# A change to a kernel

A Trainium2 kernel in raw Bass. Each change is traced through the code before it is run; then its result is given, and at the end why.

## The inputs

From the reference program:

~~~python
D_MODEL = 1024
BATCH = 1
SEQ = 256
DEPTH = 1
MEM_LEN = 256
EPS = 1e-6
FOX_HEADS = 8
FOX_HEAD_DIM = 64
FOX_WIDTH = FOX_HEADS * FOX_HEAD_DIM
FOX_BLOCK = 128
FORGET_BIAS_INIT = 3.0
GLA_HEADS = 4
GLA_KEY_DIM = 64
GLA_VAL_DIM = 128
GLA_QK_WIDTH = GLA_HEADS * GLA_KEY_DIM
GLA_V_WIDTH = GLA_HEADS * GLA_VAL_DIM
GLA_GATE_RANK = 16
GLA_GATE_TAU = 16.0
GLA_CHUNK = 64
MIX_WIDTH = FOX_WIDTH + GLA_V_WIDTH
IN_WIDTHS = (FOX_WIDTH, FOX_WIDTH, FOX_WIDTH, FOX_HEADS, GLA_QK_WIDTH, GLA_QK_WIDTH, GLA_V_WIDTH, GLA_V_WIDTH, GLA_GATE_RANK)
IN_PROJ_WIDTH = 3096
X_HEADS = 4
X_HEAD_DIM = 128
X_WIDTH = X_HEADS * X_HEAD_DIM
N_GROUPS = 4
EXPERTS_PER_GROUP = 4
N_EXPERTS = N_GROUPS * EXPERTS_PER_GROUP
TOP_K = 2
D_EXPERT = 512
MOE_BLOCK = 128
RESID_SCALE = 0.5
DEPTH_2 = 2
N_MIXERS = 3
GRID_W = 64
Q_BLOCK = 128
D_FF = 2816
FFN_RES = 0.5
DIFF_HEAD_DIM = 64
DIFF_HEADS = D_MODEL // (2 * DIFF_HEAD_DIM)
ROPE_THETA = 500000.0
ROPE_DIMS = DIFF_HEAD_DIM // 4
NA_WIN_H = 8
def setup_inputs(seed=0):
    out = dict(first_inputs(seed))
    for name, value in second_inputs(seed + 1).items():
        if name != "x":
            out[name + "_2"] = value
    return out
def setup_inputs(seed=0):
    import zlib
    import numpy as np
    out = dict(_drawn_inputs(seed))
    spreads = {}
    factors = {'mem_norm': 5.818,
     'b_alpha': 3.219,
     'fox_out_gain': 2.744,
     'gla_out_gain': 4.023,
     'cross_norm': 8.0,
     'moe_norm': 2.809,
     'b_router_group': 4.709,
     'b_router_expert': 4.803,
     'na_rpb_2': 2.717}
    for name, (base, spread) in spreads.items():
        noise = np.random.default_rng([zlib.crc32(name.encode()), seed]).standard_normal(out[name].shape)
        drawn = base * np.exp(spread * noise) if base else spread * noise
        out[name] = jnp.asarray(drawn.astype(out[name].dtype))
    for name, factor in factors.items():
        out[name] = (out[name] * factor).astype(out[name].dtype)
    return out
~~~

## The kernel

This version passes the check below. Parts that the changes do not touch are left out, as marked.

~~~python
from contextlib import ExitStack
import numpy as np
import concourse.bass as bass
from concourse import mybir
F32 = mybir.dt.float32
F32R = mybir.dt.float32r
U8 = mybir.dt.uint8
I32 = mybir.dt.int32
U32 = mybir.dt.uint32
ALU = mybir.AluOpType
ACT = mybir.ActivationFunctionType
AX = mybir.AxisListType
P = 128
S = 256
NT = S // P
D = 1024
KD = D // P
EPS = 1e-6
NEG = -1e30
LOWEST = -3e38
CHUNK = 2048
RAW = 6
SPLIT = 3
LO_V = 1280
# ... lines 25 to 30 stand in the diff
          ("moe", 3 * MOE_GROUPS), ("ffn1_0", 3 * FF_GROUPS), ("diff_in", 12), ("diff_out", 4),
          ("ffn2_0", 3 * FF_GROUPS), ("ffn1_1", 3 * FF_GROUPS), ("na_in", 12), ("na_out", 4),
          ("ffn2_1", 3 * FF_GROUPS)]
START, _n = {}, 0
for _name, _count in PHASES:
    START[_name] = _n
# ... lines 37 to 41 left out
TURN_BANKS = {name: 2 if name == "cross_y" else 4 for name in TURNS}
TURN_BASE = {name: sum(TURN_BANKS[x] for x in TURNS[:i]) for i, name in enumerate(TURNS)}
NORMS = ["mix", "mem", "cross", "moe", "final", "ffn1_0", "ffn1_0_p", "diff", "diff_p", "ffn2_0",
         "ffn2_0_p", "ffn1_1", "ffn1_1_p", "na", "na_p", "ffn2_1", "ffn2_1_p"]
NORM_AT = {name: i for i, name in enumerate(NORMS)}
NORM_FACTOR = {"ffn1_0_p": 0.5, "ffn2_0_p": 0.5, "ffn1_1_p": 0.5, "ffn2_1_p": 0.5}
# ... lines 48 to 54 stand in the diff
PROJ_AT = {name: i for i, name in enumerate(PROJ)}
PROJ_CHUNK = {}
for _i, _name in enumerate(PROJ):
# ... lines 58 to 69 left out
QKT0 = {"gla": 0, "fox": 1, "cross": 3, "diff": 5, "na": 9}
# ... lines 71 to 77 stand in the diff
    c[:, C_IDENT:C_IDENT + P] = s == t
    c[:, C_IOTA:C_IOTA + 4] = np.arange(4)
# ... lines 80 to 89 left out
    c[:, C_CAUSAL + P:C_CAUSAL + 2 * P] = np.where(t > s, NEG, 0.0)
# ... lines 91 to 96 stand in the diff
        m[:, l] = (s // (2 * h) == t // (2 * h)) & (s % (2 * h) < h) & (t % (2 * h) >= h)
    m[:, LEVELS] = s == t
    return c, m.reshape(P, (LEVELS + 1) * P).view(np.int32)
def two_blocks(nc, a, out):
    with ExitStack() as ctx:
        def sb(name, shape, dt=F32):
            return ctx.enter_context(nc.sbuf_tensor("sb_" + name, shape, dt))
        def sem(name):
            return ctx.enter_context(nc.semaphore(name))
        raw = sb("raw", [P, RAW, CHUNK])
        w_hi = sb("w_hi", [P, SPLIT, CHUNK], F32R)
        w_lo = sb("w_lo", [P, SPLIT, CHUNK], F32R)
        x = sb("x", [P, NT, D])
        x_hi = sb("x_hi", [P, NT, KD, P], F32R)
        x_lo = sb("x_lo", [P, NT, KD, P], F32R)
        y = sb("y", [P, NT, D])
        h_hi = sb("h_hi", [P, 2, 2, S], F32R)
        h_lo = sb("h_lo", [P, 2, 2, S], F32R)
        fb = sb("fb", [P, 2048])
# ... lines 116 to 119 left out
        rstd = sb("rstd", [P, len(NORMS), NT])
# ... lines 121 to 123 left out
        hrstd = sb("hrstd", [P, 16])
        negmax = sb("negmax", [P, 3, 2])
# ... lines 126 to 132 stand in the diff
        neghalf = const[:, C_NEGHALF:C_NEGHALF + 16]
        rope = const[:, C_ROPE:C_ROPE + 32].rearrange("p (t c j) -> p t c j", t=NT, c=2)
        silu = fb[:, 0:1024].rearrange("p (r t f) -> p r t f", r=2, t=NT)
        hid = fb[:, 1024:2048].rearrange("p (r t f) -> p r t f", r=2, t=NT)
        junk = fb[:, 0:D]
        def region(at, n):
            return arena[:, at:at + n]
# ... lines 140 to 157 left out
        tri, ones = mixc[:, 0:P], mixc[:, P:2 * P]
# ... lines 159 to 161 left out
        zeros = sb("zeros", [P, 512], mybir.dt.bfloat16)
# ... lines 163 to 178 left out
        xqT = region(6144, 1024).rearrange("p (f s) -> p f s", f=4)
# ... lines 180 to 185 stand in the diff
        q2T = region(2560, 2048).rearrange("p (f s) -> p f s", f=8)
# ... lines 187 to 193 left out
        namask = mask_words[:, 0:64].bitcast(F32)
        raw_landed = [sem(f"raw_landed{i}") for i in range(RAW)]
        hi_done, lo_v_done, lo_p_done = sem("hi_done"), sem("lo_v_done"), sem("lo_p_done")
        weights_used = sem("weights_used")
        x_landed, const_landed, mixw_landed, mem_landed = (
            sem("x_landed"), sem("const_landed"), sem("mixw_landed"), sem("mem_landed"))
        router_landed, diffw_landed = sem("router_landed"), sem("diffw_landed")
        nab_landed, namask_landed = sem("nab_landed"), sem("namask_landed")
# ... lines 202 to 206 left out
        gu_t0, silu_done, hid_done = sem("gu_t0"), sem("silu_done"), sem("hid_done")
        hid_turned, hid_hi, hid_lo = sem("hid_turned"), sem("hid_hi"), sem("hid_lo")
        sum_t0, resid_done = sem("sum_t0"), sem("resid_done")
# ... lines 210 to 212 left out
        pv_done, pv_taken = sem("pv_done"), sem("pv_taken")
        head_sums, head_rstd = sem("head_sums"), sem("head_rstd")
        logits_done, logits_out = sem("logits_done"), sem("logits_out")
        ga_turned, ga_out, alpha_done, alpha_out = (
            sem("ga_turned"), sem("ga_out"), sem("alpha_done"), sem("alpha_out"))
        logits_in, logsig_abs, logsig_ln, logsig_done = sem("logits_in"), sem("logsig_abs"), sem("logsig_ln"), sem("logsig_done")
        decay_done, gb_out, suffix_out, ct_out = (
            sem("decay_done"), sem("gb_out"), sem("suffix_out"), sem("ct_out"))
        ks_ready, u_done, state_ready, qb_ready, expb_ready = (
            sem("ks_ready"), sem("u_done"), sem("state_ready"), sem("qb_ready"), sem("expb_ready"))
        diff_ready, decay_exp, z_ready, level_done, level_out = (
# ... lines 224 to 229 stand in the diff
        dve_chain, act_chain, pool_chain = sem("dve_chain"), sem("act_chain"), sem("pool_chain")
# ... lines 231 to 247 left out
        FFN = {"moe": MOE_GROUPS, "ffn1_0": FF_GROUPS, "ffn2_0": FF_GROUPS, "ffn1_1": FF_GROUPS,
# ... lines 249 to 281 left out
        def shifted(value, it, per):
            return value if it is None else it * per + value
# ... lines 284 to 307 left out
                def step(n, g, it=None):
                    load(n, gate_up(name, g + 1, 0, it), it)
                    load(n + 1, gate_up(name, g + 1, 4, it), it)
                    load(n + 2, down(name, g, it), it)
# ... lines 312 to 344 left out
        def _(pe):
            def products(bank, xh, xl, wh, wl, first, last):
                pe.matmul(bank, xh, wh, start=first, stop=False)
                pe.matmul(bank, xh, wl, start=False, stop=False)
                return pe.matmul(bank, xl, wh, start=False, stop=last)
            def weights(n, it=None):
                pe.wait_ge(lo_v_done, shifted(n + 1, it, 6))
                pe.wait_ge(lo_p_done, shifted(n + 1, it, 6))
# ... lines 353 to 397 left out
            def swiglu(name):
# ... lines 399 to 412 left out
                def turn_hidden(g, it=None):
                    par = (gu0 + g) % 2
                    pe.wait_ge(hid_done, shifted(NT * (gu0 + g + 1), it, 2 * NT))
                    for f in range(2):
                        for t in range(NT):
                            last = pe.transpose(psum[:, 2 * par, f * S + t * P:f * S + t * P + P],
                                                hid[:, par, t, f * P:f * P + P], ident)
                    last.then_inc(hid_turned, 1)
                def down_sum(n, g, it=None, first=False, final=False):
# ... lines 422 to 424 left out
                    for t in range(NT):
                        for f in range(2):
                            for half in range(2):
                                c = slice(1024 * f + 512 * half, 1024 * f + 512 * half + 512)
                                bank = psum[:, 4 + 2 * t + half, :]
                                hh, hl = (h[:, par, f, t * P:t * P + P] for h in (h_hi, h_lo))
# ... lines 431 to 438 left out
                def step(n, g, it=None, first=False):
                    gate_up_half(n, g + 1, 0, it)
                    turn_hidden(g, it)
                    gate_up_half(n + 1, g + 1, 1, it)
                    down_sum(n + 2, g, it, first)
# ... lines 444 to 447 left out
                with pe.Fori(0, (groups - 1) // 2) as it:
                    step(base + 2, 0, it)
                    step(base + 5, 1, it)
                if groups % 2 == 0:
# ... lines 452 to 457 stand in the diff
                        c = 2 * (QKT0[name] + b) + i
# ... lines 459 to 651 left out
            input_ready("cross_y")
# ... lines 653 to 663 stand in the diff
            turn("diff")
# ... lines 665 to 729 left out
        def _(act):
            ahead, gains, squares = [0], [0], [0]
            def hi(n, it=None):
                act.wait_ge(raw_landed[n % RAW], shifted(32 * (n // RAW + 1), it, 32))
                if n >= SPLIT:
                    act.wait_ge(weights_used, shifted(n - SPLIT + 1, it, 6))
                act.activation(w_hi[:, n % SPLIT, :], raw[:, n % RAW, :], ACT.Copy).then_inc(hi_done, 1)
            def split_through(n):
                while ahead[0] <= min(n, CHUNKS - 1):
                    hi(ahead[0])
                    ahead[0] += 1
# ... lines 741 to 805 left out
            def residual_squares(name, count):
                for t in range(NT):
                    act.wait_ge(resid_done, count + t + 1)
                    square(name, t, x[:, t, :])
            def norm_turn_resid(name, count):
                for t in range(NT):
                    act.wait_ge(resid_done, count + t + 1)
# ... lines 813 to 815 left out
            def swiglu(name):
                base, groups, gu0 = START[name], FFN[name], GU0[name]
                def gated(n, g, it=None):
# ... lines 819 to 825 stand in the diff
                                       scale=rstd[:, NORM_AT[name], t:t + 1]).then_inc(silu_done, 1)
                def take_hidden(g, it=None):
                    par = (gu0 + g) % 2
                    act.wait_ge(hid_turned, shifted(gu0 + g + 1, it, 2))
                    act.activation(h_hi[:, par, :, :], psum[:, 2 * par, :].rearrange("p (f s) -> p f s", f=2),
                                   ACT.Copy).then_inc(hid_hi, 1)
# ... lines 832 to 834 left out
                def step(n, g, it=None):
                    split(n + 2, it)
                    take_hidden(g, it)
                    split(n + 3, it)
                    gated(n, g + 1, it)
                    split(n + 4, it)
                split_through(base + 3)
                act.wait_ge(rstd_ready, NORM_AT[name] + 1)
                gated(base, 0)
                peel = name == "ffn2_1"
                with act.Fori(0, (groups - 1) // 2 - peel) as it:
                    step(base + 2, 0, it)
                    step(base + 5, 1, it)
                for g in range((groups - 1) // 2 * 2 - 2 * peel, groups - 1):
# ... lines 849 to 854 stand in the diff
            act.dma_start(bias_g[:, 0:8], row(a["b_forget"][0], 8)).then_inc(mixw_landed, 16)
            act.dma_start(bias_g[:, 8:264], row(a["b_alpha"][0], 256)).then_inc(mixw_landed, 16)
            act.dma_start(w_alpha[0:16, :], a["w_alpha_up"][0]).then_inc(mixw_landed, 16)
            act.dma_start(mixc, a["consts"][:, C_TRI:C_CAUSAL + 2 * P]).then_inc(mixw_landed, 16)
# ... lines 859 to 895 left out
            act.wait_ge(turned, TURN_BASE["mix_y"] + 4)
# ... lines 897 to 902 stand in the diff
            split_through(START["mix_out"] + 5)
# ... lines 904 to 911 left out
            take_turns("cross_y")
# ... lines 913 to 931 stand in the diff
            square_sum("ffn1_0_p", "ffn1_0")
# ... lines 933 to 957 left out
        def _(dve):
            ahead, chained, resid = [0], [0], [0]
            def lo(n, it=None):
                dve.wait_ge(hi_done, shifted(n + 1, it, 6))
                dve.tensor_tensor(w_lo[:, n % SPLIT, 0:LO_V], raw[:, n % RAW, 0:LO_V],
                                  w_hi[:, n % SPLIT, 0:LO_V].bitcast(F32), ALU.subtract).then_inc(lo_v_done, 1)
            def split_through(n):
                while ahead[0] <= min(n, CHUNKS - 1):
                    lo(ahead[0])
                    ahead[0] += 1
            def link(ins):
                chained[0] += 1
                ins.then_inc(dve_chain, 1)
                dve.wait_ge(dve_chain, chained[0])
# ... lines 972 to 1118 left out
            def swiglu(name):
# ... lines 1120 to 1131 left out
                def take_hidden(g, it=None):
                    par = (gu0 + g) % 2
                    dve.wait_ge(hid_hi, shifted(gu0 + g + 1, it, 2))
                    dve.tensor_tensor(h_lo[:, par, :, :], psum[:, 2 * par, :].rearrange("p (f s) -> p f s", f=2),
                                      h_hi[:, par, :, :].bitcast(F32), ALU.subtract).then_inc(hid_lo, 1)
# ... lines 1137 to 1139 left out
                def step(n, g, it=None):
                    split(n + 2, it)
                    take_hidden(g, it)
                    split(n + 3, it)
                    hidden(g + 1, it)
                    split(n + 4, it)
# ... lines 1146 to 1148 left out
                with dve.Fori(0, (groups - 1) // 2 - peel) as it:
                    step(base + 2, 0, it)
                    step(base + 5, 1, it)
                for g in range((groups - 1) // 2 * 2 - 2 * peel, groups - 1):
# ... lines 1153 to 1158 stand in the diff
            take_turns("mix")
            split_through(2)
# ... lines 1161 to 1166 left out
            dve.sem_inc(logits_out, 1)
# ... lines 1168 to 1261 left out
            dve.sem_inc(turn_src, 2)
            take_turns("cross_y")
            residual("cross_out")
            scaled("moe", x)
# ... lines 1266 to 1273 stand in the diff
                                              b_router, ALU.mult, ALU.add))
# ... lines 1275 to 1288 stand in the diff
                link(dve.max(top, e8))
# ... lines 1290 to 1309 stand in the diff
            for t in range(NT):
                dve.scalar_tensor_tensor(x[:, t, :], x[:, t, :], rstd[:, i, t:t + 1], gain[:, i % 2, :], ALU.mult,
                                         ALU.mult).then_inc(resid_done, 1)
                resid[0] += 1
            dve.wait_ge(resid_done, resid[0])
            dve.sem_inc(gain_used, 1)
# ... lines 1316 to 1384 left out
            def lo(n, it=None):
                pool.wait_ge(hi_done, shifted(n + 1, it, 6))
                pool.tensor_tensor(w_lo[:, n % SPLIT, LO_V:CHUNK], raw[:, n % RAW, LO_V:CHUNK],
                                   w_hi[:, n % SPLIT, LO_V:CHUNK].bitcast(F32), ALU.subtract).then_inc(lo_p_done, 1)
            def split_through(n):
                while ahead[0] <= min(n, CHUNKS - 1):
                    lo(ahead[0])
                    ahead[0] += 1
            def link(ins):
                chained[0] += 1
                ins.then_inc(pool_chain, 1)
                pool.wait_ge(pool_chain, chained[0])
# ... lines 1397 to 1491 left out
    consts, masks = shape_constants()
# ... lines 1493 to 1502 left out
~~~

## The check

Each version is built for the chip and then run in the instruction-level simulator with its race detector on. The run must end, and the outputs must be finite and agree with the reference within bounds. A version can fail by a data race, a semaphore race, a deadlock, NaN or inf, wrong values, a read of memory that it has not written, or a refusal by the build. The simulator fills memory that was never written with NaN and refuses most reads of bytes that still belong to an earlier tile. The race detector takes semaphore waits and drains, with what follows from them, as order. Queue order serves between TensorE's matmuls and transposes, except in the row-tile case below; on another engine it does not order a compute instruction's write after an earlier compute instruction's read, whatever the distance. It also counts as data races, when nothing orders them, two engines on one PSUM bank and 32-partition quadrant, reads included; two matmuls from different row tiles of one tiling mode into one bank and quadrant; and two Pool instructions in which different Q7 cores both read or both write the same 16 partitions, the cores being counted from each operand's start partition. A wait on an engine's compute instruction covers its earlier compute instructions. Most reads of SBUF or PSUM bytes last written under another tensor's name are refused, padding included.

## Change 1, to the kernel above

~~~diff
--- before.py
+++ after.py
@@ -25,6 +25,7 @@
 GROUP = 256
 FF_GROUPS = 2816 // GROUP
 MOE_GROUPS = 16 * 512 // GROUP
+WINDOWS = 4
 GLA_C = 64
 LEVELS = 6
 PHASES = [("mix_in", 12), ("mix_out", 4), ("mem_kv", 4), ("cross_q", 2), ("cross_out", 2),
@@ -48,7 +49,7 @@
 SCORE_SCALE = {"mix": 64 ** -0.5, "cross": 128 ** -0.5, "diff": 64 ** -0.5, "na": 64 ** -0.5}
 SCALED = list(SCORE_SCALE)
 MIX_LOADS = 9
-SUMS = ["mix_out", "cross_out", "moe", "ffn1_0", "diff_out", "ffn2_0", "ffn1_1", "na_out", "ffn2_1"]
+SUMS = ["mix_out", "cross_out", "ffn1_0", "diff_out", "ffn2_0", "ffn1_1", "na_out", "ffn2_1"]
 SUM_AT = {name: i for i, name in enumerate(SUMS)}
 PROJ = ["gg", "gqk", "gv", "fq", "fk", "fv", "xk", "xv", "xq", "dq0", "dq1", "dk0", "dk1", "dv0",
         "dv1", "nq0", "nq1", "nk0", "nk1", "nv0", "nv1"]
@@ -71,7 +72,7 @@
 HEADNORMS = ["gla", "fox", "diff"]
 C_IDENT, C_IOTA, C_NEGHALF, C_ROPE = 0, 128, 132, 148
 C_TRI, C_ONES, C_CUM, C_SUF, C_CAUSAL = 180, 308, 436, 564, 692
-C_NAMASK, C_END = 948, 1012
+C_NAMASK, C_SLOT, C_END = 948, 1012, 1140
 def shape_constants():
     c = np.zeros((P, C_END), np.float32)
     s, t = np.arange(P)[:, None], np.arange(P)[None, :]
@@ -91,6 +92,7 @@
     q, k = np.arange(64)[:, None], np.arange(64)[None, :]
     left = np.clip(q - 8, 0, 48)
     c[:, C_NAMASK:C_NAMASK + 64] = np.tile(np.where((k >= left) & (k < left + 16), 0.0, NEG), (2, 1))
+    c[:, C_SLOT:C_SLOT + P] = 1 + np.arange(P)
     m = np.zeros((P, LEVELS + 1, P), np.uint8)
     for l in range(LEVELS):
         h = 1 << l
@@ -126,7 +128,7 @@
         rows = sb("rows", [P, 44, 2])
         rrow = sb("rrow", [P, 8])
         rheads = sb("rheads", [P, 8])
-        gates = sb("gates", [P, NT, 16])
+        gates = sb("gates", [P, NT, 17])
         psum = ctx.enter_context(nc.psum_tensor("psum", [P, 8, 512], F32))
         ident = const[:, C_IDENT:C_IDENT + P]
         iota4 = const[:, C_IOTA:C_IOTA + 4]
@@ -180,6 +182,19 @@
         w_router = region(10000, 160).rearrange("p (k c) -> p k c", k=KD)
         b_router = region(10160, 20)
         rt = region(10192, 512).rearrange("p (t c) -> p t c", t=NT)
+        slots = region(10704, P)
+        pick = region(0, 1024).rearrange("p (w t s) -> p w t s", w=WINDOWS, t=NT)
+        pickT = region(1024, 1024).rearrange("p (w t s) -> p w t s", w=WINDOWS, t=NT)
+        slot_y = region(2048, 1024)
+        slotv = region(3072, 17 * WINDOWS).rearrange("p (w c) -> p w c", w=WINDOWS)
+        over_slotv = region(3140, 17)
+        over_pick = region(3200, 256).rearrange("p (t s) -> p t s", t=NT)
+        over_pickT = region(3456, 256).rearrange("p (t s) -> p t s", t=NT)
+        over_x = region(3712, 1024).rearrange("p (k s) -> p k s", k=KD)
+        over_w = region(4736, 4096)
+        over_silu, over_hidT, over_hid = fb[:, 0:512], fb[:, 512:1024], fb[:, 1024:1536]
+        is_over = rt[0:1, 0, 139:140].bitcast(I32)
+        over_group = rt[0:1, 0, 128:129].bitcast(I32)
         q2 = region(0, 2048).rearrange("p (t c) -> p t c", t=NT)
         probs_2 = region(0, 1536).rearrange("p (r m k) -> p r m k", r=3, m=2)
         probsT_2 = region(1536, 1024).rearrange("p (r c) -> p r c", r=2)
@@ -224,6 +239,17 @@
             sem("level_diff"), sem("level_exp"), sem("z_ready"), sem("level_done"), sem("level_out"))
         at_zero, gla_o_done, gla_o_out = sem("at_zero"), sem("gla_o_done"), sem("gla_o_out")
         route_exp, route_in, gates_ready = sem("route_exp"), sem("route_in"), sem("gates_ready")
+        hot_ready, ranked, pick_ready, pick_turned, pickT_out = (
+            sem("hot_ready"), sem("ranked"), sem("pick_ready"), sem("pick_turned"), sem("pickT_out"))
+        slotv_done, slotv_out = sem("slotv_done"), sem("slotv_out")
+        gathered, gathered_hi, gathered_lo = sem("gathered"), sem("gathered_hi"), sem("gathered_lo")
+        slot_y_out, scattered, scatter_taken = sem("slot_y_out"), sem("scattered"), sem("scatter_taken")
+        over_known, over_in, over_taken, over_landed = (
+            sem("over_known"), sem("over_in"), sem("over_taken"), sem("over_landed"))
+        over_gate, over_up, over_silued, over_hidden = (
+            sem("over_gate"), sem("over_up"), sem("over_silued"), sem("over_hidden"))
+        over_turned, over_hidT_out, over_down = sem("over_turned"), sem("over_hidT_out"), sem("over_down")
+        over_y_out, over_scattered, over_added = sem("over_y_out"), sem("over_scattered"), sem("over_added")
         rope_done, lam_sum, lam_exp = sem("rope_done"), sem("lam_sum"), sem("lam_exp")
         nab_ready, zeros_ready = sem("nab_ready"), sem("zeros_ready")
         out_ready, out_landed = sem("out_ready"), sem("out_landed")
@@ -452,6 +478,144 @@
                     step(base + 3 * groups - 4, groups - 2)
                 turn_hidden(groups - 1)
                 down_sum(base + 3 * groups - 1, groups - 1, final=True)
+            def experts():
+                base = START["moe"]
+                def gather(w):
+                    pe.wait_ge(pick_ready, NT * (w + 1))
+                    if w >= 2:
+                        pe.wait_ge(scatter_taken, NT * (w - 2) + 1)
+                    for kk in range(2):
+                        for k in range(4):
+                            f = slice((4 * kk + k) * P, (4 * kk + k) * P + P)
+                            for t in range(NT):
+                                last = pe.matmul(psum[:, 2 + kk, k * P:k * P + P], y[:, t, f], pick[:, w, t, :],
+                                                 start=t == 0, stop=t == NT - 1)
+                        last.then_inc(gathered, 1)
+                def scatter(w):
+                    pe.wait_ge(slot_y_out, w + 1)
+                    for t in range(NT):
+                        for half in range(2):
+                            bank = 2 + half if t == 0 else 4 + 2 * (w % 2) + half
+                            last = pe.matmul(psum[:, bank, :], pickT[:, w, t, :], slot_y[:, 512 * half:512 * half + 512],
+                                             start=True, stop=True)
+                        last.then_inc(scattered, 1)
+                def gate_up_half(n, w, g, half, it=None):
+                    weights(n, it)
+                    if half == 0 and g % 8 == 0:
+                        pe.wait_ge(gathered_lo, 2 * w + 2)
+                    for k in range(4):
+                        c = slice(512 * k, 512 * k + 512)
+                        last = products(psum[:, g % 2, :], x_hi[:, w % 2, 4 * half + k, :],
+                                        x_lo[:, w % 2, 4 * half + k, :], w_hi[:, n % SPLIT, c],
+                                        w_lo[:, n % SPLIT, c], half == 0 and k == 0, half == 1 and k == 3)
+                    last.then_inc(weights_used, 1)
+                def turn_hidden(g, it=None):
+                    pe.wait_ge(hid_done, shifted(NT * (g + 1), it, 2 * NT))
+                    for f in range(2):
+                        last = pe.transpose(psum[:, g % 2, f * P:f * P + P], hid[:, g % 2, 0, f * P:f * P + P], ident)
+                    last.then_inc(hid_turned, 1)
+                def down_sum(n, w, g, it=None):
+                    weights(n, it)
+                    pe.wait_ge(hid_lo, shifted(g + 1, it, 2))
+                    for f in range(2):
+                        for half in range(2):
+                            c = slice(1024 * f + 512 * half, 1024 * f + 512 * half + 512)
+                            bank = psum[:, 4 + 2 * (w % 2) + half, :]
+                            hh, hl = (h[:, g % 2, f, 0:P] for h in (h_hi, h_lo))
+                            pe.matmul(bank, hh, w_hi[:, n % SPLIT, c], start=False, stop=False, skip_group_check=True)
+                            pe.matmul(bank, hh, w_lo[:, n % SPLIT, c], start=False, stop=False, skip_group_check=True)
+                            last = pe.matmul(bank, hl, w_hi[:, n % SPLIT, c], start=False, stop=False, skip_group_check=True)
+                    last.then_inc(weights_used, 1)
+                def step(w, g, it=None, between=None):
+                    n, w_next = base + 2 + 3 * g, (g + 1) // 8
+                    gate_up_half(n, w_next, g + 1, 0, it)
+                    if between is not None:
+                        between()
+                    turn_hidden(g, it)
+                    gate_up_half(n + 1, w_next, g + 1, 1, it)
+                    down_sum(n + 2, w, g, it)
+                pe.wait_ge(hot_ready, 1)
+                hot0, hot1 = rt[:, 0, 56:60], rt[:, 1, 56:60]
+                pe.matmul(psum[:, 5, 0:4], tri, hot0, start=True, stop=True)
+                pe.matmul(psum[:, 5, 8:12], ones, hot0, start=True, stop=False)
+                pe.matmul(psum[:, 5, 8:12], tri, hot1, start=False, stop=True)
+                pe.matmul(psum[:, 5, 16:20], ones, hot0, start=True, stop=False)
+                pe.matmul(psum[:, 5, 16:20], ones, hot1, start=False, stop=True).then_inc(ranked, 1)
+                gather(0)
+                pe.wait_ge(pick_ready, NT * WINDOWS)
+                for w in range(WINDOWS):
+                    for t in range(NT):
+                        last = pe.transpose(psum[:, 6 + w // 2, (w % 2) * 256 + t * P:(w % 2) * 256 + t * P + P],
+                                            pick[:, w, t, :], ident)
+                last.then_inc(pick_turned, 1)
+                gate_up_half(base, 0, 0, 0)
+                gate_up_half(base + 1, 0, 0, 1)
+                pe.wait_ge(gates_ready, 1)
+                for w in range(WINDOWS):
+                    for t in range(NT):
+                        last = pe.matmul(psum[:, 5, 32 + 32 * w:32 + 32 * w + 17], pick[:, w, t, :], gates[:, t, :],
+                                         start=t == 0, stop=t == NT - 1)
+                last.then_inc(slotv_done, 1)
+                pe.wait_ge(slotv_out, 1)
+                pe.wait_ge(pickT_out, 1)
+                for w in range(WINDOWS):
+                    if w >= 2:
+                        pe.wait_ge(scatter_taken, NT * (w - 1))
+                    for b in range(2):
+                        pe.matmul(psum[:, 4 + 2 * (w % 2) + b, :], zeros[:, 0:P], zeros[:, :], start=True, stop=False,
+                                  skip_group_check=True)
+                    with pe.Fori(0, 3) as it:
+                        step(w, 8 * w, it)
+                        step(w, 8 * w + 1, it)
+                    if w:
+                        scatter(w - 1)
+                    step(w, 8 * w + 6, None, (lambda: gather(w + 1)) if w < WINDOWS - 1 else None)
+                    if w < WINDOWS - 1:
+                        step(w, 8 * w + 7)
+                turn_hidden(8 * WINDOWS - 1)
+                down_sum(base + 24 * WINDOWS - 1, WINDOWS - 1, 8 * WINDOWS - 1)
+                scatter(WINDOWS - 1)
+                pe.wait_ge(over_known, 1)
+                with pe.If(pe.value_load(is_over, min_val=0, max_val=1) > 0):
+                    pe.wait_ge(scatter_taken, NT * WINDOWS)
+                    for k in range(KD):
+                        for t in range(NT):
+                            pe.matmul(psum[:, k // 4, (k % 4) * P:(k % 4) * P + P], y[:, t, k * P:k * P + P],
+                                      over_pick[:, t, :], start=t == 0, stop=t == NT - 1)
+                    for t in range(NT):
+                        pe.transpose(psum[:, 2, t * P:t * P + P], over_pick[:, t, :], ident)
+                    for t in range(NT):
+                        last = pe.matmul(psum[:, 3, 0:17], over_pick[:, t, :], gates[:, t, :], start=t == 0, stop=t == NT - 1)
+                    last.then_inc(over_in, 1)
+                    pe.wait_ge(over_taken, 1)
+                    for b in (4, 5):
+                        last = pe.matmul(psum[:, b, :], zeros[:, 0:P], zeros[:, :], start=True, stop=False, skip_group_check=True)
+                    last.then_inc(over_down, 1)
+                    with pe.Fori(0, 4) as it:
+                        for which, done in enumerate((over_gate, over_up)):
+                            pe.wait_ge(over_landed, it * 48 + (16 + 16 * which))
+                            for k in range(KD):
+                                last = pe.matmul(psum[:, which, :], over_x[:, k, :], over_w[:, 512 * k:512 * k + 512],
+                                                 start=k == 0, stop=k == KD - 1)
+                            last.then_inc(done, 1)
+                        pe.wait_ge(over_hidden, it + 1)
+                        for f in range(4):
+                            last = pe.transpose(psum[:, 2, f * P:f * P + P], over_hid[:, f * P:f * P + P], ident)
+                        last.then_inc(over_turned, 1)
+                        pe.wait_ge(over_landed, it * 48 + 48)
+                        pe.wait_ge(over_hidT_out, it + 1)
+                        for f in range(4):
+                            for half in range(2):
+                                c = slice(1024 * f + 512 * half, 1024 * f + 512 * half + 512)
+                                last = pe.matmul(psum[:, 4 + half, :], over_hidT[:, f * P:f * P + P], over_w[:, c],
+                                                 start=False, stop=False, skip_group_check=True)
+                        last.then_inc(over_down, 1)
+                    pe.wait_ge(over_y_out, 1)
+                    for t in range(NT):
+                        for half in range(2):
+                            last = pe.matmul(psum[:, 2 * t + half, :], over_pickT[:, t, :],
+                                             slot_y[:, 512 * half:512 * half + 512], start=True, stop=True)
+                    last.then_inc(over_scattered, 1)
             def qk_turn(name, q, k):
                 for b in range(QKT_BANKS[name]):
                     for i, src in enumerate((q, k)):
@@ -653,11 +817,11 @@
             out_projection("cross_out")
             turn("moe")
             input_ready("moe")
-            pe.wait_ge(router_landed, 16 * 4)
+            pe.wait_ge(router_landed, 16 * 5)
             pe.wait_ge(zeros_ready, 1)
             small(4, w_router, 20)
             pe.wait_ge(logits_out, 2)
-            swiglu("moe")
+            experts()
             turn("ffn1_0")
             input_ready("ffn1_0")
             swiglu("ffn1_0")
@@ -819,7 +983,7 @@
                     par = (gu0 + g) % 2
                     for t in range(NT):
                         if t == 0:
-                            act.wait_ge(gu_t0, shifted(gu0 + g + 1, it, 2))
+                            act.wait_ge(gu_t0, shifted(gu0 - MOE_GROUPS + g + 1, it, 2))
                         else:
                             act.wait_ge(weights_used, shifted(n + 2, it, 6))
                         act.activation(silu[:, par, t, :], psum[:, 2 * par + t, 0:GROUP], ACT.Silu,
@@ -849,6 +1013,77 @@
                     step(base + 2 + 3 * g, g)
                 ahead[0] = base + 3 * groups + 1
                 take_hidden(groups - 1)
+            def experts():
+                base = START["moe"]
+                def take_gather(w):
+                    for kk in range(2):
+                        act.wait_ge(gathered, 2 * w + kk + 1)
+                        act.activation(x_hi[:, w % 2, 4 * kk:4 * kk + 4, :],
+                                       psum[:, 2 + kk, :].rearrange("p (k c) -> p k c", k=4), ACT.Copy).then_inc(gathered_hi, 1)
+                def gated(n, w, g, it=None):
+                    act.wait_ge(weights_used, shifted(n + 2, it, 6))
+                    act.activation(silu[:, g % 2, 0, :], psum[:, g % 2, 0:GROUP], ACT.Silu,
+                                   scale=slotv[:, w, 16:17]).then_inc(silu_done, NT)
+                def take_hidden(g, it=None):
+                    act.wait_ge(hid_turned, shifted(g + 1, it, 2))
+                    act.activation(h_hi[:, g % 2, :, 0:P], psum[:, g % 2, 0:2 * P].rearrange("p (f s) -> p f s", f=2),
+                                   ACT.Copy).then_inc(hid_hi, 1)
+                def step(g, it=None, between=None):
+                    n = base + 2 + 3 * g
+                    hi(n + 2, it)
+                    if between is not None:
+                        between()
+                    take_hidden(g, it)
+                    hi(n + 3, it)
+                    gated(n, (g + 1) // 8, g + 1, it)
+                    hi(n + 4, it)
+                def take_slot_y(w):
+                    act.wait_ge(weights_used, base + 24 * (w + 1) + (2 if w < WINDOWS - 1 else 0))
+                    if w:
+                        act.wait_ge(scattered, NT * w)
+                    act.activation(slot_y, psum[:, 4 + 2 * (w % 2):6 + 2 * (w % 2), :].rearrange("p b c -> p (b c)"),
+                                   ACT.Copy).then_inc(slot_y_out, 1)
+                for t in range(NT):
+                    act.wait_ge(route_in, t + 1)
+                    act.activation(rt[:, t, 80:84], rt[:, t, 24:28], ACT.Exp, bias=rt[:, t, 64:65],
+                                   accum_out=rt[:, t, 65:66]).then_inc(route_exp, 1)
+                take_gather(0)
+                act.wait_ge(pick_turned, 1)
+                act.activation(pickT.rearrange("p w t s -> p (w t s)"), psum[:, 6:8, :].rearrange("p b c -> p (b c)"),
+                               ACT.Copy).then_inc(pickT_out, 1)
+                for t in range(NT):
+                    act.wait_ge(route_in, NT + t + 1)
+                    act.activation(rt[:, t, 67:68], rt[:, t, 66:67], ACT.Exp).then_inc(route_exp, 1)
+                split_through(base + 3)
+                act.wait_ge(slotv_out, 1)
+                gated(base, 0, 0)
+                for w in range(WINDOWS):
+                    with act.Fori(0, 3) as it:
+                        step(8 * w, it)
+                        step(8 * w + 1, it)
+                    step(8 * w + 6, None, (lambda: take_gather(w + 1)) if w < WINDOWS - 1 else None)
+                    if w < WINDOWS - 1:
+                        step(8 * w + 7)
+                        take_slot_y(w)
+                ahead[0] = base + 24 * WINDOWS + 1
+                take_hidden(8 * WINDOWS - 1)
+                split_through(base + 24 * WINDOWS + 1)
+                take_slot_y(WINDOWS - 1)
+                act.wait_ge(over_known, 1)
+                with act.If(act.value_load(is_over, min_val=0, max_val=1) > 0):
+                    group = act.value_load(over_group, min_val=0, max_val=WINDOWS - 1)
+                    with act.Fori(0, 4) as it:
+                        e = bass.ds(group * 4 + it, 1)
+                        act.wait_ge(over_down, it + 1)
+                        act.dma_start(over_w.rearrange("p (k c) -> p k c", k=KD),
+                                      a["w_expert_gate"][0][e].rearrange("e (k p) c -> p (e k) c", p=P)).then_inc(over_landed, 16)
+                        act.wait_ge(over_gate, it + 1)
+                        act.dma_start(over_w.rearrange("p (k c) -> p k c", k=KD),
+                                      a["w_expert_up"][0][e].rearrange("e (k p) c -> p (e k) c", p=P)).then_inc(over_landed, 16)
+                        act.activation(over_silu, psum[:, 0, :], ACT.Silu, scale=over_slotv[:, 16:17]).then_inc(over_silued, 1)
+                        act.wait_ge(over_up, it + 1)
+                        act.dma_start(over_w.rearrange("p (k c) -> p k c", k=4),
+                                      a["w_expert_down"][0][e].rearrange("e (k p) c -> p (e k) c", p=P)).then_inc(over_landed, 16)
             load_gains(1)
             act.dma_start(w_small[:, :, 0:8], w_in[:, 1536:1544].rearrange("(k p) c -> p k c", p=P)).then_inc(mixw_landed, 16)
             act.dma_start(w_small[:, :, 8:24], w_in[:, 3080:3096].rearrange("(k p) c -> p k c", p=P)).then_inc(mixw_landed, 16)
@@ -897,6 +1132,7 @@
             act.dma_start(mem[:, :, :], a["mem"][0].rearrange("(t p) c -> p t c", p=P)).then_inc(mem_landed, 16)
             act.dma_start(w_router[:, :, 0:4], a["w_router_group"][0].rearrange("(k p) c -> p k c", p=P)).then_inc(router_landed, 16)
             act.dma_start(w_router[:, :, 4:20], a["w_router_expert"][0].rearrange("(k p) c -> p k c", p=P)).then_inc(router_landed, 16)
+            act.dma_start(slots, a["consts"][:, C_SLOT:C_END]).then_inc(router_landed, 16)
             act.dma_start(b_router[:, 0:4], row(a["b_router_group"][0], 4)).then_inc(router_landed, 16)
             act.dma_start(b_router[:, 4:20], row(a["b_router_expert"][0], 16)).then_inc(router_landed, 16)
             take_turns("mix_y")
@@ -913,19 +1149,13 @@
             split_through(START["cross_out"] + 3)
             norm_turn_resid("moe", NT)
             split_through(START["moe"] + 2)
-            for t in range(NT):
-                g8, top, sc = rt[:, t, 24:32], rt[:, t, 40:48], rt[:, t, 64:80]
-                act.wait_ge(route_in, 2 * t + 1)
-                act.activation(rt[:, t, 80:84], g8[:, 0:4], ACT.Exp, bias=sc[:, 0:1], accum_out=sc[:, 1:2]).then_inc(route_exp, 1)
-                act.wait_ge(route_in, 2 * t + 2)
-                act.activation(sc[:, 3:4], sc[:, 2:3], ACT.Exp).then_inc(route_exp, 1)
-            swiglu("moe")
+            experts()
             split_through(START["moe"] + 3 * MOE_GROUPS + 1)
             residual_squares("final", 2 * NT)
             norm_turn_resid("ffn1_0", 3 * NT)
             act.dma_start(subln, row(a["diff_subln_2"][0], P)).then_inc(diffw_landed, 16)
             act.dma_start(lamv, row(a["diff_lambda_2"][0].rearrange("a b -> (a b)"), 256)).then_inc(diffw_landed, 16)
-            act.dma_start(namask, a["consts"][:, C_NAMASK:C_END]).then_inc(namask_landed, 16)
+            act.dma_start(namask, a["consts"][:, C_NAMASK:C_SLOT]).then_inc(namask_landed, 16)
             act.wait_ge(lam_sum, 1)
             act.activation(lams[:, 2:4], lams[:, 0:2], ACT.Exp).then_inc(lam_exp, 1)
             swiglu("ffn1_0")
@@ -1153,6 +1383,93 @@
                     step(base + 2 + 3 * g, g)
                 ahead[0] = base + 3 * groups + 1
                 take_hidden(groups - 1)
+            def take_gather(w):
+                for kk in range(2):
+                    dve.wait_ge(gathered_hi, 2 * w + kk + 1)
+                    part = (slice(None), w % 2, slice(4 * kk, 4 * kk + 4), slice(None))
+                    dve.tensor_tensor(x_lo[part], psum[:, 2 + kk, :].rearrange("p (k c) -> p k c", k=4),
+                                      x_hi[part].bitcast(F32), ALU.subtract).then_inc(gathered_lo, 1)
+            def experts():
+                base = START["moe"]
+                def hidden(w, g, it=None):
+                    e = bass.ds(it + (g % 8) // 2, 1) if it is not None else slice((g % 8) // 2, (g % 8) // 2 + 1)
+                    by_group = slotv[:, w, 4 * w:4 * w + 4]
+                    dve.wait_ge(silu_done, shifted(NT * (g + 1), it, 2 * NT))
+                    dve.scalar_tensor_tensor(hid[:, g % 2, 0, :], psum[:, g % 2, GROUP:2 * GROUP], by_group[:, e],
+                                             silu[:, g % 2, 0, :], ALU.mult, ALU.mult).then_inc(hid_done, NT)
+                def take_hidden(g, it=None):
+                    dve.wait_ge(hid_hi, shifted(g + 1, it, 2))
+                    dve.tensor_tensor(h_lo[:, g % 2, :, 0:P], psum[:, g % 2, 0:2 * P].rearrange("p (f s) -> p f s", f=2),
+                                      h_hi[:, g % 2, :, 0:P].bitcast(F32), ALU.subtract).then_inc(hid_lo, 1)
+                def step(g, it=None, between=None):
+                    n = base + 2 + 3 * g
+                    lo(n + 2, it)
+                    if between is not None:
+                        between()
+                    take_hidden(g, it)
+                    lo(n + 3, it)
+                    hidden((g + 1) // 8, g + 1, it)
+                    lo(n + 4, it)
+                def take_scatter(w):
+                    if w:
+                        dve.wait_ge(scatter_taken, NT * w)
+                    for t in range(NT):
+                        dve.wait_ge(scattered, NT * w + t + 1)
+                        banks = psum[:, 2:4, :] if t == 0 else psum[:, 4 + 2 * (w % 2):6 + 2 * (w % 2), :]
+                        x_ = x[:, t, :].rearrange("p (b c) -> p b c", b=2)
+                        dve.tensor_tensor(x_, x_, banks, ALU.add).then_inc(scatter_taken, 1)
+                split_through(base + 3)
+                dve.wait_ge(slotv_done, 1)
+                dve.tensor_copy(slotv, psum[:, 5, 32:160].rearrange("p (w c) -> p w c", w=WINDOWS)[:, :, 0:17]).then_inc(slotv_out, 1)
+                dve.wait_ge(slotv_out, 1)
+                hidden(0, 0)
+                for t in range(NT):
+                    link(dve.tensor_scalar(rt[:, t, 105:106], rt[:, t, 104:105], -128.0, None, ALU.add))
+                    dve.tensor_scalar(over_pick[:, t, :], slots, rt[:, t, 105:106], None, ALU.is_equal)
+                v = rt[:, 0, :]
+                link(dve.max(v[:, 120:128], v[:, 112:120]))
+                link(dve.max_index(v[:, 128:136].bitcast(U32), v[:, 120:128], v[:, 112:120]))
+                link(dve.tensor_scalar(v[:, 138:139], v[:, 120:121], P + 0.5, None, ALU.is_gt))
+                dve.tensor_copy(v[:, 139:140].bitcast(I32), v[:, 138:139]).then_inc(over_known, 1)
+                for w in range(WINDOWS):
+                    with dve.Fori(0, 3) as it:
+                        step(8 * w, it)
+                        step(8 * w + 1, it)
+                    if w:
+                        take_scatter(w - 1)
+                    step(8 * w + 6, None, (lambda: take_gather(w + 1)) if w < WINDOWS - 1 else None)
+                    if w < WINDOWS - 1:
+                        step(8 * w + 7)
+                ahead[0] = base + 24 * WINDOWS + 1
+                take_hidden(8 * WINDOWS - 1)
+                split_through(base + 24 * WINDOWS + 1)
+                take_scatter(WINDOWS - 1)
+                dve.wait_ge(over_known, 1)
+                with dve.If(dve.value_load(is_over, min_val=0, max_val=1) > 0):
+                    group = dve.value_load(over_group, min_val=0, max_val=WINDOWS - 1)
+                    dve.wait_ge(scatter_taken, NT * WINDOWS)
+                    dve.wait_ge(over_in, 1)
+                    dve.tensor_copy(over_x.rearrange("p k s -> p (k s)"), psum[:, 0:2, :].rearrange("p b c -> p (b c)"))
+                    dve.tensor_copy(over_pickT.rearrange("p t s -> p (t s)"), psum[:, 2, 0:256])
+                    dve.tensor_copy(over_slotv, psum[:, 3, 0:17]).then_inc(over_taken, 1)
+                    dve.wait_ge(over_taken, 1)
+                    with dve.Fori(0, 4) as it:
+                        dve.wait_ge(over_silued, it + 1)
+                        dve.wait_ge(over_up, it + 1)
+                        dve.scalar_tensor_tensor(over_hid, psum[:, 1, :], over_slotv[:, bass.ds(group * 4 + it, 1)],
+                                                 over_silu, ALU.mult, ALU.mult).then_inc(over_hidden, 1)
+                        dve.wait_ge(over_turned, it + 1)
+                        dve.tensor_copy(over_hidT, psum[:, 2, :]).then_inc(over_hidT_out, 1)
+                    dve.wait_ge(over_down, 5)
+                    dve.tensor_copy(slot_y, psum[:, 4:6, :].rearrange("p b c -> p (b c)")).then_inc(over_y_out, 1)
+                    dve.wait_ge(over_scattered, 1)
+                    for t in range(NT):
+                        dve.tensor_tensor(x[:, t, :], x[:, t, :], psum[:, 2 * t:2 * t + 2, :].rearrange("p b c -> p (b c)"),
+                                          ALU.add).then_inc(over_added, 1)
+                    dve.wait_ge(over_added, NT)
+                dve.wait_ge(scatter_taken, NT * WINDOWS)
+                dve.sem_inc(resid_done, NT)
+                resid[0] += NT
             dve.wait_ge(x_landed, 16)
             dve.wait_ge(const_landed, 16)
             scaled("mix", x)
@@ -1266,8 +1583,9 @@
             take_turns("moe")
             split_through(START["moe"] + 2)
             dve.wait_ge(logits_done, 2)
-            dve.wait_ge(router_landed, 16 * 4)
+            dve.wait_ge(router_landed, 16 * 5)
             dve.wait_ge(rstd_ready, NORM_AT["moe"] + 1)
+            dve.memset(rt[:, 0, 112:120], NEG)
             link(dve.memset(rt[:, :, 24:40], NEG))
             for t in range(NT):
                 link(dve.scalar_tensor_tensor(rt[:, t, 0:20], psum[:, 4, t * 64:t * 64 + 20], rstd[:, NORM_AT["moe"], t:t + 1],
@@ -1275,14 +1593,29 @@
             dve.sem_inc(logits_out, 1)
             for t in range(NT):
                 v = rt[:, t, :]
-                g8, e8, top, idx, sc = v[:, 24:32], v[:, 32:40], v[:, 40:48], v[:, 48:56].bitcast(U32), v[:, 64:80]
-                hot, pick = v[:, 56:60], v[:, 84:92]
+                g8, top, idx, sc = v[:, 24:32], v[:, 40:48], v[:, 48:56].bitcast(U32), v[:, 64:80]
                 link(dve.tensor_copy(g8[:, 0:4], v[:, 0:4]))
                 link(dve.max(top, g8))
                 link(dve.max_index(idx, top, g8))
                 dve.tensor_scalar(sc[:, 0:1], top[:, 0:1], -1.0, None, ALU.mult).then_inc(route_in, 1)
                 link(dve.tensor_copy(sc[:, 4:5], idx[:, 0:1]))
-                link(dve.tensor_scalar(hot, iota4, sc[:, 4:5], None, ALU.is_equal))
+                link(dve.tensor_scalar(v[:, 56:60], iota4, sc[:, 4:5], None, ALU.is_equal))
+            dve.sem_inc(hot_ready, 1)
+            dve.wait_ge(ranked, 1)
+            for t in range(NT):
+                v = rt[:, t, :]
+                link(dve.tensor_tensor(v[:, 96:100], psum[:, 5, 8 * t:8 * t + 4], v[:, 56:60], ALU.mult))
+                link(dve.tensor_reduce(v[:, 104:105], v[:, 96:100], AX.X, ALU.add))
+            dve.tensor_copy(rt[:, 0, 112:116], psum[:, 5, 16:20])
+            for w in range(WINDOWS):
+                for t in range(NT):
+                    dve.tensor_scalar(pick[:, w, t, :], slots, rt[:, t, 104:105], rt[:, t, 56 + w:57 + w],
+                                      ALU.is_equal, ALU.mult).then_inc(pick_ready, 1)
+            take_gather(0)
+            for t in range(NT):
+                v = rt[:, t, :]
+                e8, top, idx, sc = v[:, 32:40], v[:, 40:48], v[:, 48:56].bitcast(U32), v[:, 64:80]
+                hot, two = v[:, 56:60], v[:, 84:92]
                 link(dve.tensor_scalar(e8[:, 0:4], v[:, 4:8], hot[:, 0:1], None, ALU.mult))
                 for g in range(1, 4):
                     link(dve.scalar_tensor_tensor(e8[:, 0:4], v[:, 4 + 4 * g:8 + 4 * g], hot[:, g:g + 1], e8[:, 0:4], ALU.mult, ALU.add))
@@ -1290,20 +1623,20 @@
                 link(dve.max_index(idx, top, e8))
                 dve.tensor_tensor(sc[:, 2:3], top[:, 1:2], top[:, 0:1], ALU.subtract).then_inc(route_in, 1)
                 link(dve.tensor_copy(sc[:, 4:6], idx[:, 0:2]))
-                dve.wait_ge(route_exp, 2 * t + 2)
+                dve.wait_ge(route_exp, NT + t + 1)
                 link(dve.tensor_scalar(sc[:, 6:7], sc[:, 3:4], 1.0, None, ALU.add))
                 link(dve.tensor_tensor(sc[:, 6:7], sc[:, 6:7], sc[:, 1:2], ALU.mult))
                 link(dve.reciprocal(sc[:, 7:8], sc[:, 6:7]))
                 link(dve.tensor_tensor(sc[:, 7:8], sc[:, 7:8], rstd[:, NORM_AT["moe"], t:t + 1], ALU.mult))
                 link(dve.tensor_tensor(sc[:, 8:9], sc[:, 7:8], sc[:, 3:4], ALU.mult))
-                dve.tensor_scalar(pick[:, 0:4], iota4, sc[:, 4:5], sc[:, 7:8], ALU.is_equal, ALU.mult)
-                link(dve.tensor_scalar(pick[:, 4:8], iota4, sc[:, 5:6], sc[:, 8:9], ALU.is_equal, ALU.mult))
-                link(dve.tensor_tensor(pick[:, 0:4], pick[:, 0:4], pick[:, 4:8], ALU.add))
+                dve.tensor_scalar(two[:, 0:4], iota4, sc[:, 4:5], sc[:, 7:8], ALU.is_equal, ALU.mult)
+                link(dve.tensor_scalar(two[:, 4:8], iota4, sc[:, 5:6], sc[:, 8:9], ALU.is_equal, ALU.mult))
+                link(dve.tensor_tensor(two[:, 0:4], two[:, 0:4], two[:, 4:8], ALU.add))
                 for g in range(4):
-                    last = dve.tensor_scalar(gates[:, t, 4 * g:4 * g + 4], pick[:, 0:4], hot[:, g:g + 1], None, ALU.mult)
-                link(last)
-            swiglu("moe")
-            residual("moe")
+                    dve.tensor_scalar(gates[:, t, 4 * g:4 * g + 4], two[:, 0:4], hot[:, g:g + 1], None, ALU.mult)
+                link(dve.tensor_copy(gates[:, t, 16:17], rstd[:, NORM_AT["moe"], t:t + 1]))
+            dve.sem_inc(gates_ready, 1)
+            experts()
             i = NORM_AT["final"]
             dve.wait_ge(rstd_ready, i + 1)
             dve.wait_ge(gain_landed[i % 2], 16 * (i // 2 + 1))
~~~

### Trace

1. Hunks in order.
   - `WINDOWS = 4`; `SUMS` loses "moe".
   - `C_SLOT` adds 128 constant columns holding 1..128.
   - `gates` grows from 16 to 17 columns.
   - New arena views: `slots` 10704, `pick` 0, `pickT` 1024, `slot_y` 2048, `slotv` 3072, and `over_*` from 3140 to 8832. Over views of `fb` are added too.
   - 27 new semaphores.
   - PE `experts()`: rank, gather, gate/up, down and scatter, using banks 0 to 7, plus an overflow `If`.
   - ACT `experts()`, the shifted `gu_t0` wait, the `slots` DMA, and the `namask` slice ending at `C_SLOT`.
   - DVE `take_gather`, `experts()` and split routing; `router_landed` waits become 80.

2. View sizes. `slotv` is 3072..3140, `over_slotv` 3140..3157, `over_pick` 3200..3456, `over_pickT` 3456..3712, `over_x` 3712..4736, `over_w` 4736..8832. They are disjoint. `rt` is 10192..10704 with 256 columns per t, so column 139 fits, and `slots` follows it. The arena length and the place of `mixc` are in omitted lines, so nothing is concluded about them. `gates` grows by 8 bytes.

3. Constants. `C_NAMASK` 948 + 64 = 1012 = `C_SLOT`, and the end is 1140. `mixc` ends at 692 + 256 = 948. The `namask` DMA now stops at `C_SLOT`, 64 columns as before. Five router DMAs give 80, which both printed waits ask for.

4. Ranking. DVE makes `hot` for both t with linked writes, then `sem_inc(hot_ready, 1)`. PE fills bank 5 columns 0:4, 8:12 and 16:20. Each group closes before the next `start`, so the clearing of the bank's written bits harms nothing: the Trainium skill says `first_mm` clears bits, not data. Bank 4's logits are guarded by `logits_out` 2. With an inclusive `tri`, the rank is 1..count, matching `slots`.

5. Routing order. `route_in` counts 1,2 in the first loop and 3,4 in the second; ACT waits 1,2, then 3,4. `route_exp` reaches 3 and 4 for DVE's `NT + t + 1`. Could this deadlock, since ACT does `take_gather(0)` and `pickT` in between? PE needs only `pick_ready` 2 and then 8, which DVE posts before its second loop. DVE's own `take_gather(0)` waits only for ACT's `gathered_hi`. PE's first gate/up needs splits base and base+1, done by `split_through(START["moe"] + 2)`. No cycle.

6. Bank 5 reuse. The `slotv` matmuls write columns 32..145 after `gates_ready`, which DVE raises after its rank and count reads were covered by later links. DVE's copy reads 17 of every 32 columns, all written. PE waits `slotv_out` before zeroing banks 4 and 5. Closed on both sides.

7. Chunk loop. Window w, trip it: `n = base + 2 + 3 * g` moves 6 chunks per two steps, matching `shifted(..., it, 6)`. Trips 0..2 cover g = 8w..8w+5; 8w+6 and 8w+7 are static. The last step is g = 30, n = base+92; its `hi(n + 4)` is base+96, so `ahead = base + 97`. `hi(base+97)` wants `weights_used` base+95, which step 30's `down_sum` posts before the final one. That closes without circularity.

8. Expert index. In the loop, `hidden(g + 1)` uses it+0 for 8w+2it+1 and it+1 for 8w+2it+2. The trip it=2 ends at g 8w+6 with index 3. Step 8w+7 goes to window w+1, index 0. All match two 256-wide groups per expert.

9. Hidden ring. `turn_hidden(g)` overwrites bank g%2 after `hid_done` 2(g+1); each `hidden` adds `NT`. The next gate/up into that bank comes after `down_sum(g)` waited `hid_lo` g+1. `silu`, `hid` and `h_hi` are rewritten only after `hid_turned` or `hid_hi` g+1, which cover the readers of g-1 or g-2. Totals after 32 groups are 64, 64, 32, 32, 32, as the next `swiglu` with GU0 32 expects. Only `gu_t0` is not raised, hence `gu0 - MOE_GROUPS`.

10. Does the removed ACT wait on `rstd_ready` expose `junk` against `silu`? ACT's first `gated` waits `slotv_out`, which follows DVE's `rstd_ready` wait and therefore ACT's squares. Ordered.

11. Gather/scatter banks 2 and 3.
   - `gather(1)` follows PE's `gathered_lo` 2 wait at g=0.
   - `gather(2)`, in window 1, waits `scatter_taken` 1, scatter(0)'s t=0 read.
   - `gather(3)` waits 3.
   - scatter(1) into banks 2 and 3 follows the `gathered_lo` 6 wait at g=16.

   `x_hi[:, w % 2]` is rewritten after `gathered`, which covers PE's gate/up reads two windows back.

12. Accumulator banks. Window 1 zeroes 6 and 7 after `pickT_out`. Window 2 zeroes 4 and 5 after `scatter_taken` 2, window 3 zeroes 6 and 7 after 4. `take_slot_y(0)` waits `weights_used` base+26: step 7's down chunk is base+25, count base+26. ACT's preceding `hi(base+27)` needs only base+25. `slot_y` is rewritten after `scattered` 2w. DVE's `take_scatter(w-1)` precedes its `take_gather(w+1)`, and PE's scatter precedes gather likewise. No circular wait.

13. Values. `pickT` flattening w*256 + t*128 agrees with banks 6 and 7. Empty slots get zero gate and zero rstd from the matmul, so stay finite. The gate includes rstd as before, and column 16 scales the Silu. `x` is updated in place, each window after the first waiting `scatter_taken`. The old `residual` body is omitted, so its exact form is not shown; a plain add is consistent with its role.

14. Overflow. Only one group of 256 tokens can exceed 128, and its ranks minus 128 fit. `over_known` follows linked max, index and compare, so all three loads of `is_over` see written bytes; `over_pick` is earlier on DVE and covered. In the loop the three DMAs to `over_w` are each issued after `over_down`, `over_gate` and `over_up`. Counts per trip are 48, with waits 16, 32, 48, so no two transfers share the semaphore in flight. The final `over_down` is 1 + 4 = 5. Bank 0's Silu read reaches PE through `over_silued` and `over_hidden`; bank 2 through `over_hidT_out`. `e k` strides merge: 8 × 65536 = 524288. Closed.

15. Hand-over. `resid_done` goes 4 to 6 after `scatter_taken` 8 and, inside the branch, `over_added` 2. ACT waits 5 and 6. Phase "ffn1_0" then reads x in order, and `SUM_AT` moves uniformly with the missing "moe" sum.

16. Weighing. No printed line yields a fault. The riskiest new access is the reuse of banks 2 and 3 by gather and scatter, closed for the cases listed in step 11 by `pe.wait_ge(scatter_taken, NT * (w - 2) + 1)` and `gathered_lo`. The residual risk is the omitted placement of `mixc`, and builder handling of the branch. The forecast is that the version passes.

Verdict before the run: it passes the check (chance of passing: 73 in 100).

### Result

The version passed the check.

## Why change 1 passed

A near version deadlocked:

~~~text
DeadlockException: Deadlock detected!
simulate(): machine quiescent with 18 timeline(s) still parked — deadlock:
  Core 0: PE waits for DVE, DVE waits for ACT, ACT waits for PE.
  The program has branches, so an instruction said to be still to come may never run.
  Core 0: PE is stuck at I-3237 (Matmult, kernel.py:444): hid_done (Sem133) is 64 and must be >= 66. DVE I-8360 (TensorS
~~~

From that version to this one (the hunks that bear on the fault; 8 others are left out):

~~~diff
--- before.py
+++ after.py
@@ -50,5 +50,5 @@
 SCALED = list(SCORE_SCALE)
 MIX_LOADS = 9
-SUMS = ["mix_out", "cross_out", "moe", "ffn1_0", "diff_out", "ffn2_0", "ffn1_1", "na_out", "ffn2_1"]
+SUMS = ["mix_out", "cross_out", "ffn1_0", "diff_out", "ffn2_0", "ffn1_1", "na_out", "ffn2_1"]
 SUM_AT = {name: i for i, name in enumerate(SUMS)}
 PROJ = ["gg", "gqk", "gv", "fq", "fk", "fv", "xk", "xv", "xq", "dq0", "dq1", "dk0", "dk1", "dv0",
@@ -984,5 +984,5 @@
                     for t in range(NT):
                         if t == 0:
-                            act.wait_ge(gu_t0, shifted(gu0 + g + 1, it, 2))
+                            act.wait_ge(gu_t0, shifted(gu0 - MOE_GROUPS + g + 1, it, 2))
                         else:
                             act.wait_ge(weights_used, shifted(n + 2, it, 6))
~~~

The place where the near version broke was the hand-over from `experts()` to the next `swiglu`. `experts()` still advances `silu_done`, `hid_done`, `hid_turned`, `hid_hi` and `hid_lo` for 32 groups, but never raises `gu_t0`. The rule comes from the code: a wait's target must not exceed the increments that can be issued before it. `MOE_GROUPS` is 16 * 512 // 256 = 32, so `act.wait_ge(gu_t0, shifted(gu0 - MOE_GROUPS + g + 1, it, 2))` asks for 1 at group 0 of "ffn1_0".

The near version asked for `gu0 + g + 1`, which is 33. Its message has PE at a Matmult with `hid_done` at 64, which is 32 * `NT`, needing 66, which is `NT * (gu0 + g + 1)` with gu0 32 and g 0. So the expert phase had finished. DVE then likely waits `silu_done` from ACT, and ACT waits `gu_t0` from PE; the message does not name those two semaphores. In the kernel before the change, moe ran `swiglu`, so its groups counted.

Removing "moe" from `SUMS` likely prevents a similar stall on `sum_t0`, which `experts()` does not raise either; its waiting lines are left out, and that stall alone was not run.

On a chip. No chip run of this version is shown, and a pass in the simulator leaves that open.

The trace in hindsight. The forecast was right. Step 9 decided it: "Only `gu_t0` is not raised, hence `gu0 - MOE_GROUPS`", with totals 64, 64, 32, 32, 32, and the near run's 64 against 66 confirms the 64 of `hid_done`; the message shows none of the other four. The word "Only" holds for the hidden ring, which is that step's subject: outside the ring, `experts()` raises no `sum_t0` either; step 15 covers that through `SUM_AT`. Step 16 named banks 2 and 3 as riskiest; the near run instead stopped at `hid_done`, which points to the `gu_t0` count.

Among the steps resting on left-out lines: 2 (arena length), 4 (`tri` inclusive), 9 (GU0, now supported by the message), 10 (that `rstd_ready` follows ACT's squares), 13 (`residual`) and 15 (use of `SUM_AT`). The pass settles the builder's acceptance of the branch. Whether the overflow branch was taken in the run is not shown.

To carry over. When one phase of a shared routine is replaced, list each semaphore the old phase raised, see which the new one still raises, and recompute every later cumulative wait target, including indices taken from phase lists.
